# A change to a kernel

A Trainium2 kernel in raw Bass. Each change is traced through the code before it is run; then its result is given, and at the end why.

## The inputs

From the reference program:

~~~python
D_MODEL = 2048
BATCH = 1
SEQ = 512
DEPTH = 1
DEC_BATCH = 8
DEC_SEQ = 1
PAST_LEN = 2048
PAGE_SIZE = 128
HEAD_DIM = 128
N_HEADS = D_MODEL // HEAD_DIM
N_KV_HEADS = 4
KV_GROUP = N_HEADS // N_KV_HEADS
ATT_WIDTH = N_HEADS * HEAD_DIM
KV_WIDTH = N_KV_HEADS * HEAD_DIM
IDX_HEADS = 16
IDX_DIM = 128
IDX_SCALE = (IDX_HEADS * IDX_DIM) ** -0.5
TOPK_MAX = 256
Q_BLOCK = 128
POOL_WINDOWS = (2, 4, 8, 16)
POOL_GROUPS = 4
POOL_WIDTH = D_MODEL // 2
POOL_GROUP_DIM = POOL_WIDTH // POOL_GROUPS
POOL_STATE = max(POOL_WINDOWS) - 1
ROPE_THETA = 10000.0
EPS = 1e-6
IN_SIZES = (ATT_WIDTH, KV_WIDTH, KV_WIDTH, IDX_HEADS * IDX_DIM, IDX_DIM, IDX_HEADS,
            ATT_WIDTH, POOL_WIDTH, POOL_WIDTH, D_MODEL, D_MODEL)
IN_WIDTH = sum(IN_SIZES)
kernel_name = 'dsa_pool_gated_hybrid_step'
_drawn_inputs = setup_inputs
def setup_inputs(seed: int = 0) -> dict:
    key = jax.random.key(seed)
    ks = jax.random.split(key, 20)
    f = jnp.float32
    n_pages = PAST_LEN // PAGE_SIZE
    n_used = DEC_BATCH * n_pages
    n_pool = n_used + max(n_used // 4, 1)
    def nrm(k, shape, s):
        return jax.random.normal(k, shape, f) * s
    page_table = jax.random.permutation(ks[8], n_pool)[:n_used].reshape(DEC_BATCH, n_pages).astype(jnp.int32)
    return {
        'x_prompt': nrm(ks[0], (BATCH, SEQ, D_MODEL), 1.0),
        'x_sample': nrm(ks[1], (DEC_BATCH, DEC_SEQ, D_MODEL), 1.0),
        'c_prompt': nrm(ks[2], (BATCH, D_MODEL), 1.0),
        'c_sample': nrm(ks[3], (DEC_BATCH, D_MODEL), 1.0),
        'cache_k': nrm(ks[4], (DEPTH, n_pool, PAGE_SIZE, N_KV_HEADS, HEAD_DIM), 1.0),
        'cache_v': nrm(ks[5], (DEPTH, n_pool, PAGE_SIZE, N_KV_HEADS, HEAD_DIM), 1.0),
        'cache_kidx': nrm(ks[6], (DEPTH, n_pool, PAGE_SIZE, IDX_DIM), 1.0),
        'state_pool': nrm(ks[7], (DEPTH, DEC_BATCH, POOL_STATE, POOL_WIDTH), 1.0),
        'page_table': page_table,
        'g_norm': 1.0 + nrm(ks[9], (DEPTH, D_MODEL), 0.01),
        'w_ada': nrm(ks[10], (DEPTH, D_MODEL, 3 * D_MODEL), 0.5 * D_MODEL ** -0.5),
        'b_ada': nrm(ks[11], (DEPTH, 3 * D_MODEL), 0.01),
        'w_in': nrm(ks[12], (DEPTH, D_MODEL, IN_WIDTH), D_MODEL ** -0.5),
        'w_pool': nrm(ks[13], (DEPTH, POOL_GROUPS, POOL_GROUP_DIM, POOL_GROUP_DIM), POOL_GROUP_DIM ** -0.5),
        's_pool': 1.0 + nrm(ks[14], (DEPTH, POOL_WIDTH), 0.1),
        'w_a_proj': nrm(ks[15], (DEPTH, ATT_WIDTH, D_MODEL), ATT_WIDTH ** -0.5),
        'w_b_proj': nrm(ks[16], (DEPTH, POOL_WIDTH, D_MODEL), POOL_WIDTH ** -0.5),
        'w_out': nrm(ks[17], (DEPTH, D_MODEL, D_MODEL), D_MODEL ** -0.5),
        'g_final': 1.0 + nrm(ks[18], (D_MODEL,), 0.01),
    }
def setup_inputs(seed=0):
    import zlib
    import numpy as np
    out = dict(_drawn_inputs(seed))
    spreads = {}
    factors = {'g_norm': 5.916, 'b_ada': 4.969, 'g_final': 5.658}
    for name, (base, spread) in spreads.items():
        noise = np.random.default_rng([zlib.crc32(name.encode()), seed]).standard_normal(out[name].shape)
        drawn = base * np.exp(spread * noise) if base else spread * noise
        out[name] = __import__('jax').numpy.asarray(drawn.astype(out[name].dtype))
    for name, factor in factors.items():
        out[name] = (out[name] * factor).astype(out[name].dtype)
    return out
~~~

## The kernel

This version passes the check below. Parts that the changes do not touch are left out, as marked.

~~~python
from contextlib import ExitStack
import numpy as np
import concourse.bass as bass
import concourse.mybir as mybir
F32 = mybir.dt.float32
F32R = mybir.dt.float32r
BF16 = mybir.dt.bfloat16
U32 = mybir.dt.uint32
I32 = mybir.dt.int32
ALU = mybir.AluOpType
ACT = mybir.ActivationFunctionType
AX = mybir.AxisListType
P = 128
D = 2048
KT = D // P
SEQ = 512
NB = 8
TOK = SEQ + NB
HALF = TOK // 2
HEADS = 16
KVH = 4
# ... lines 22 to 28 left out
EPS = 1e-6
ATT_SCALE = P ** -0.5
IDX_SCALE = (HEADS * P) ** -0.5
MASKED = -1e30
TAKEN = -3e38
C_Q, C_K, C_V, C_QI, C_KI, C_WI = 0, 2048, 2560, 3072, 5120, 5248
C_GA, C_U, C_GB, C_MA, C_MB = 5264, 7312, 8336, 9360, 11408
CHUNKS = 4 * NB
# ... lines 37 to 43 stand in the diff
RING_SEM = [RING_AT[u] % STAGES for u in range(ADA_UNITS)]
RING_USE = [RING_SEM[:u].count(RING_SEM[u]) for u in range(ADA_UNITS)]
STAGE_ADA = [RING_SEM.count(i) for i in range(STAGES)]
Q_A, Q_B, Q_C, Q_D, Q_E, Q_F1, Q_F2, Q_G, Q_END = 0, 9, 13, 29, 37, 53, 61, 69, 77
N_A, N_B, N_C, N_D, N_E, N_F1, N_F2, N_G = 0, 9, 11, 27, 35, 51, 59, 67
OFF = [0, 128, 384, 768, 1280]
S_AT = [(0, 0), (1, 0), (0, 128), (2, 0)]
PT_AT = {(qb, kb): sum(4 - k for k in range(kb)) + qb - kb for kb in range(4) for qb in range(kb, 4)}
# ... lines 52 to 60 left out
    at = 0
    def enter(self, i, first, per):
        self.base += self.k
        self.at = self.base + (i - first) * per
# ... lines 65 to 68 left out
        self.at, self.k = self.base, 0
ROW_GROUPS = (slice(0, 5, 4), slice(1, 2, 1), slice(2, 3, 1), slice(3, 4, 1))
def build(nc, t, out):
# ... lines 72 to 78 left out
    def at(name, off, shape, dt=F32):
        size = int(np.prod(shape[1:])) * (2 if dt == BF16 else 4)
        assert off + size <= 229368 - BASE, (name, off, size)
        return nc.alloc_sbuf_tensor_at(name, shape, dt, offset=BASE + off)
    act_hi = at("act_hi", 0, [P, KT, TOK], F32R)
    act_lo = at("act_lo", 33280, [P, KT, TOK], F32R)
# ... lines 85 to 89 left out
    ident = at("ident", A0, [P, P])
    misc = at("misc", A0 + 768, [P, 512])
    qSm = at("qSm", A0 + 2816, [P, 528])
    sgaS = at("sgaS", A0 + 5376, [P, HEADS, NB])
    attS = at("attS", A0 + 5888, [P, HEADS, NB])
    A1 = A0 + 6400
    xs = at("xs", A1, [NB, D])
    scoreS = at("scoreS", A1, [NB, PAST + 8])
    ys = at("ys", A1, [NB, D])
    A2 = A1 + 8256
# ... lines 100 to 106 stand in the diff
    wiW = at("wiW", A2 + 2048, [P, KT, 32])
    mA = at("mA", TAIL, [P, KT, 9])
    mB = at("mB", TAIL + 576, [P, KT, 9])
    tri = at("tri", TAIL + 1152, [P, P])
    rows_cs = at("rows_cs", TAIL + 1664, [P, P])
    rows_cp = at("rows_cp", TAIL + 2176, [16, P])
    rows_b = at("rows_b", TAIL + 2688, [48, P])
    rows_gs = at("rows_gs", TAIL + 3200, [24, P])
    A3 = A2 + 128
    cosT = at("cosT", A3 + 8192, [P, TOK])
    sinT = at("sinT", A3 + 10272, [P, TOK])
    kiT = at("kiT", A3 + 12352, [P, TOK])
    accS = at("accS", A3 + 14432, [P, 1280])
    reluP = at("reluP", A3 + 19552, [P, 1280])
    qiT = [at(f"qiT{p}", A3 + 24672 + 2080 * p, [P, TOK]) for p in range(2)]
    swp = at("swp", A3 + 28832, [P, TOK])
    ebuf = at("ebuf", A3 + 30912, [P, TOK])
    wiT = at("wiT", A3 + 32992, [HEADS, TOK])
    kT = at("kT", A2, [P, KVH, TOK])
# ... lines 126 to 130 left out
    silu_ga = at("silu_ga", BG, [P, HEADS, TOK])
    ktok = at("ktok", A3 + 52224, [P, 4, 512])
    stok = at("stok", A3 + 60416, [NB, 2, 512])
    vT = [at(f"vT{p}", A3 + 64512 + 2080 * p, [P, TOK]) for p in range(2)]
# ... lines 135 to 137 left out
    qiS = at("qiS", A3 + 71232, [P, 288])
    eye8 = at("eye8", A3 + 72384, [HEADS, P])
# ... lines 140 to 148 left out
    pool_hi = at("pool_hi", A2, [P, 8, TOK], F32R)
    pool_lo = at("pool_lo", A2 + 16640, [P, 8, TOK], F32R)
    big1 = at("big1", A2, [P, KT, TOK])
    big2 = at("big2", A2 + 33280, [P, KT, TOK])
    Z0 = A2 + 33280
# ... lines 154 to 158 left out
    pooled = at("pooled", Z0 + 21760, [P, 2, TOK])
# ... lines 160 to 162 left out
    Z = A2 + 66560
    e_back = at("e_back", Z, [P, TOK])
    s_back = at("s_back", Z + 2080, [P, TOK])
# ... lines 166 to 170 left out
    ksel = [at("ksel0", Z + 5216, [P, 2, 512]), at("ksel1", A2 + 12 * 2080, [P, 2, 512])]
    vsel = [at("vsel0", Z + 9312, [P, 2, 512]), at("vsel1", A2 + 14 * 2080, [P, 2, 512])]
    rowf = at("rowf", A1, [NB, 6, 256])
    kselT = at("kselT", A1, [P, KVH, 256])
    pS = at("pS", A1 + 4096, [P, 256])
    pST = at("pST", A1 + 5120, [P, 64])
    oS = at("oS", A1 + 5376, [P, P])
    att_stage = [at(f"att_stage{s}", Z + 5216 + 2048 * s if s < 4 else A1 + 2048 * (s - 4), [P, SEQ])
# ... lines 179 to 181 left out
    gate_unit = [at("gate_unit0", Z + 5216, [P, 2048]), at("gate_unit1", A1, [P, 2048])]
    gate_row = at("gate_row", TAIL + 1664, [NB + 1, 512])
    yrow = at("yrow", A2, [P, 4, D])
    sm = at("sm", Z, [P, KT, 32])
    gate_p = at("gate_p", A2 + 33280, [P, D])
    gate_s = at("gate_s", A2 + 41472, [NB, D])
    gfin = at("gfin", A2 + 49664, [P, D])
    xch = at("xch", A2 + 57856, [P, 4, 512])
# ... lines 190 to 211 left out
    qiS_rows = qiS[:].rearrange("p (r x) -> p r x", x=144)[:, :, 0:P].rearrange("p r (j c) -> p r j c", c=32)
    vS = misc[:, 480:512].rearrange("p (k b) -> p k b", b=NB)
    acc = [ctx.enter_context(nc.psum_tensor(f"acc{p}", [P, 2, 512], F32)) for p in range(2)]
    ps = ctx.enter_context(nc.psum_tensor("ps", [P, 4, 512], F32))
# ... lines 216 to 218 left out
    att_dram = nc.dram_tensor("att_dram", (HEADS, P, SEQ), F32).ap()
# ... lines 220 to 224 left out
    unit_done = [sem(f"unit_done{p}") for p in range(2)]
    acc_free = [sem(f"acc_free{p}") for p in range(2)]
    S = sem
    ksel_new, ksel_landed = ([sem(f"ksel_{n}{p}") for p in range(2)] for n in ("new", "landed"))
    vsel_new, vsel_landed = ([sem(f"vsel_{n}{p}") for p in range(2)] for n in ("new", "landed"))
    w_in, w_ada, w_a, w_b, w_out = (t[n][0] for n in ("w_in", "w_ada", "w_a_proj", "w_b_proj", "w_out"))
    def cols(w, c):
        return w[:, bass.ds(c, P)].rearrange("(k p) n -> p k n", p=P)
    def quarter(w, kq, c):
        return w[kq * 512:(kq + 1) * 512, bass.ds(c, 512)].rearrange("(k p) n -> p k n", p=P)
    def wi_rows(j):
        return acc[1][32 * j:32 * j + HEADS, :, 0:HALF]
# ... lines 237 to 240 left out
    def _(sp):
        def load(q, p, src, first=False):
            if not first:
                sp.wait_ge(lo_ready[p], q - 1 + p)
            k, n = src.shape[1], src.shape[2]
            dst = raw[p][:, 0:k * n].rearrange("p (k n) -> p k n", n=n)
            sp.dma_start(dst, src).then_inc(raw_landed[p], 16)
        def load_ada(u):
# ... lines 249 to 258 stand in the diff
                load(Q_A + 1, 0, cols(w_in, C_QI), first=True)
            if u == LATE + 2:
                sp.wait_ge(S("ring_done"), RING_LAST[1] + 1)
                load(Q_A, 1, cols(w_in, C_KI), first=True)
            load_ada(u)
            if u == 0:
                sp.dma_start(xs[:], t["x_sample"].rearrange("b s d -> (b s) d")).then_inc(S("xs_landed"), 16)
# ... lines 266 to 271 left out
        sp.dma_start(wiW[:], w_in[:, C_WI:C_WI + 32].rearrange("(k p) n -> p k n", p=P)
                     ).then_inc(S("tables_landed"), 16)
        load(Q_A + 1, 1, cols(w_in, C_QI + P))
        sp.wait_ge(S("ring_done"), ADA_UNITS)
        sp.dma_start(cosT[:], t["k_cos"]).then_inc(S("rope_landed"), 16)
        sp.dma_start(sinT[:], t["k_sin"]).then_inc(S("rope_landed"), 16)
        with sp.Fori(1, 8) as i:
            load(Q_A + 1 + i, 0, cols(w_in, C_QI + 256 * i))
            load(Q_A + 1 + i, 1, cols(w_in, C_QI + P + 256 * i))
        for j in range(8):
            load(Q_B + j // 2, j % 2, cols(w_in, C_K + P * j))
        sp.wait_ge(S("ki_tok_ready"), 1)
        sp.dma_start(out["kidx_p"].rearrange("(t p) d -> p t d", p=P), kitok[:]).then_inc(S("out_front"), 16)
        sp.dma_start(out["kidx_s"], kistok[:]).then_inc(S("out_front"), 16)
        load(Q_C, 0, cols(w_in, C_Q))
        load(Q_C, 1, cols(w_in, C_GA))
        sp.wait_ge(S("kv_evac"), 8)
        sp.dma_start(out["k_p"].rearrange("(t p) d -> p t d", p=P), ktok[:]).then_inc(S("out_front"), 16)
        sp.dma_start(out["v_p"].rearrange("(t p) d -> p t d", p=P), vtok[:]).then_inc(S("out_front"), 16)
        sp.wait_ge(S("stok_ready"), 1)
        sp.dma_start(out["k_s"], stok[:, 0, :]).then_inc(S("out_front"), 16)
        sp.dma_start(out["v_s"], stok[:, 1, :]).then_inc(S("out_front"), 16)
        with sp.Fori(1, HEADS) as h:
            load(Q_C + h, 0, cols(w_in, C_Q + P * h))
            load(Q_C + h, 1, cols(w_in, C_GA + P * h))
        load(Q_D, 0, cols(w_in, C_U))
        load(Q_D, 1, cols(w_in, C_U + P))
        load(Q_D + 1, 0, cols(w_in, C_GB))
        load(Q_D + 1, 1, cols(w_in, C_GB + P))
        sp.wait_ge(S("att_stored"), HEADS * 16)
        sp.wait_ge(S("front_done"), 1)
        sp.dma_start(wpool[:], t["w_pool"][0].rearrange("g (c p) d -> p g c d", p=P)).then_inc(S("pool_landed"), 16)
        sp.dma_start(state[:], t["state_pool"][0].rearrange("b s c -> (b s) c")).then_inc(S("pool_landed"), 16)
        sp.dma_start(out["pool_s"][:, 0:STATE - 1, :], t["state_pool"][0, :, 1:STATE, :]).then_inc(S("out_pool"), 16)
        for g in range(4):
            if g:
                load(Q_D + 2 * g + 1, 0, cols(w_in, C_GB + 256 * g))
                load(Q_D + 2 * g + 1, 1, cols(w_in, C_GB + 256 * g + P))
            if g < 3:
                load(Q_D + 2 * g + 2, 0, cols(w_in, C_U + 256 * g + 256))
                load(Q_D + 2 * g + 2, 1, cols(w_in, C_U + 256 * g + 256 + P))
            else:
                load(Q_E, 0, cols(w_in, C_MB))
                load(Q_E, 1, cols(w_b, 0))
# ... lines 316 to 319 left out
        with sp.Fori(Q_E + 1, Q_F1) as q:
            load(q, 0, cols(w_in, P * q + (C_MB - P * Q_E)))
            load(q, 1, cols(w_b, P * q - P * Q_E))
        load(Q_F1, 0, cols(w_in, C_MA))
        load(Q_F1, 1, cols(w_in, C_MA + P))
        with sp.Fori(1, 8) as i:
            load(Q_F1 + i, 0, cols(w_in, C_MA + 256 * i))
            load(Q_F1 + i, 1, cols(w_in, C_MA + 256 * i + P))
        load(Q_F2, 0, cols(w_a, 0))
        load(Q_F2, 1, cols(w_a, P))
# ... lines 330 to 344 left out
        for n in range(2, 2 * 8):
            load(Q_F2 + n // 2, n % 2, cols(w_a, P * n))
# ... lines 347 to 349 left out
            c, part = divmod(n - 4, 3)
            if n >= 4 and part < 2:
                load_gate_unit(4 * c + 2 * part)
                load_gate_unit(4 * c + 2 * part + 1)
            if n >= 7 and part == 0:
# ... lines 355 to 357 left out
        for kq in range(2):
            load(Q_G, kq, quarter(w_out, kq, 0))
# ... lines 360 to 363 left out
        for kq in range(2, 4):
            sp.wait_ge(S("sample_used"), kq - 1)
            load(Q_G + 1, kq - 2, quarter(w_out, kq, 0))
# ... lines 367 to 375 left out
        for c in range(1, 4):
            for kq in range(4):
                sp.wait_ge(S("sample_used"), 4 * c + kq - 1)
                load(Q_G + 2 * c + kq // 2, kq % 2, quarter(w_out, kq, 512 * c))
# ... lines 380 to 389 left out
    def _(pool):
        def low_part(p, a, b):
            return nc.gpsimd.tensor_tensor(wlo[p][:, a:b], raw[p][:, a:b], whi[p][:, a:b].bitcast(F32), ALU.subtract)
        def lo(q, p, n=2048):
            pool.wait_ge(hi_ready[p], q + p)
            for part in range(3):
                low_part(p, part * n // 4, (part + 1) * n // 4)
            low_part(p, 3 * n // 4, n).then_inc(lo_ready[p], 1)
        pool.wait_ge(S("ring_done"), RING_LAST[4] + 1)
# ... lines 399 to 408 stand in the diff
                pool.wait_ge(S("si_T"), u - 2)
# ... lines 410 to 419 stand in the diff
                gather(u)
            lo(Q_B + (j + 2) // 2, j % 2)
        gather(CHUNKS - 1)
# ... lines 423 to 432 stand in the diff
            pool.wait_ge(S("attn_pv"), h)
            value_head(h)
        lo(Q_D, 1)
        with pool.Fori(Q_D + 1, Q_E) as q:
            lo(q, 0)
            lo(q, 1)
        with pool.Fori(Q_E, Q_F1) as q:
# ... lines 440 to 444 left out
            lo(q, 1, n=1024)
        lo(Q_F1, 0)
        lo(Q_F1, 1)
# ... lines 448 to 458 left out
        for n in range(1, 2 * (Q_F2 - Q_F1) + 1):
            lo(Q_F1 + (n + 1) // 2, (n + 1) % 2)
# ... lines 461 to 466 left out
        with pool.Fori(Q_F2 + 1, Q_G) as q:
            lo(q, 0)
            lo(q, 1)
        with pool.Fori(Q_G, Q_END) as q:
            lo(q, 0)
            lo(q, 1)
    @block.scalar
    def _(act):
        def hi(q, p, first=False, n=2048):
            act.wait_ge(raw_landed[p], 16 * (q + p))
            if not first:
                act.wait_ge(unit_done[p], q)
            nc.scalar.copy(whi[p][:, 0:n], raw[p][:, 0:n]).then_inc(hi_ready[p], 1)
# ... lines 480 to 483 left out
        for dst, src in (
                         (rows_cs[:], t["c_sample"].rearrange("b (t p) -> (b t) p", p=P)),
                         (rows_cp[:], t["c_prompt"].rearrange("b (t p) -> (b t) p", p=P)),
                         (ident[:], t["k_ident"]),
# ... lines 488 to 511 left out
        def mod_rows(c):
            act.wait_ge(S("ring_done"), 4 * (c + 1))
# ... lines 514 to 532 left out
        act.wait_ge(S("ring_done"), RING_LAST[2] + 1)
        hi(Q_A + 1, 0, first=True)
        mod_rows(2)
        act.wait_ge(S("ring_done"), RING_LAST[3] + 1)
        hi(Q_A, 1, first=True)
# ... lines 538 to 553 left out
        hi(Q_A + 1, 1)
        hi(Q_A + 2, 0)
        hi(Q_A + 2, 1)
        relu_scores(0, first=True)
        with act.Fori(1, 8) as i:
            hi(Q_A + 2 + i, 0)
            relu_scores(2 * i - 1)
            hi(Q_A + 2 + i, 1)
            relu_scores(2 * i)
        def chunk_keys(u):
            act.wait_ge(S("si_T"), u + 1)
            if u >= 4:
                act.wait_ge(S("si_qk"), u // 4)
            nc.scalar.copy(kiTc[u % 4][:].rearrange("p (c r) -> p r c", r=4),
                           ps[:, 2, :].rearrange("p (r c) -> p r c", r=4)).then_inc(S("si_ka"), 1)
        def block_relu(n, width=512):
            act.wait_ge(S("si_qk"), 2 * n + 2 if n < 4 else 9)
            if n:
                act.wait_ge(S("si_hr"), n)
            nc.scalar.activation(reluS[:, 0:width], ps[:, 3, 0:width], ACT.Relu).then_inc(S("si_relu"), 1)
        def chunks_of_tile(j):
            for u in range(4 * j - 4, 4 * j):
                if u and u % NB == 0:
                    block_relu(u // NB - 1)
                chunk_keys(u)
        relu_scores(15)
        hi(Q_B + 1, 0)
        act.wait_ge(S("idx_acc"), HEADS)
        for j in range(1, 8):
# ... lines 583 to 594 stand in the diff
            act.wait_ge(unit_done[1], q + 1)
            if not first:
                act.wait_ge(S("sga_ready"), h)
            nc.scalar.activation(halves(ebuf[:]), accv[1], ACT.Exp, scale=-1.0).then_inc(S("ega_ready"), 1)
            act.wait_ge(S("nm_ready"), h + 1)
            for b in range(4):
                bank, c = S_AT[b]
# ... lines 602 to 610 left out
        with act.Fori(1, HEADS) as h:
            body_c(h)
        act.wait_ge(S("attn_T"), HEADS)
        nc.scalar.copy(probT[:, 0:512], ps[:, 0, :]).then_inc(S("pt_act"), 1)
        act.wait_ge(S("attn_evac"), HEADS)
        act.dma_start(att_dram[HEADS - 1], silu_ga[:, HEADS - 1, 0:SEQ]).then_inc(S("att_stored"), 16)
        for g in range(4):
            q = Q_D + 2 * g
            hi(q + 1, 0)
            hi(q + 1, 1)
            if g == 0:
                act.wait_ge(S("att_stored"), HEADS * 16)
                act.wait_ge(S("front_done"), 1)
            for j in range(2):
                act.wait_ge(unit_done[j], q + 2)
# ... lines 626 to 628 left out
                hi(q + 2, j)
# ... lines 630 to 632 left out
        def merge_b(j, first=False, n=1024):
            q = Q_E + j
            hi(q + 1, 0)
            if not first:
                act.wait_ge(S("smb_ready"), j)
            nc.scalar.activation(halves(e_back[:]), accv[0], ACT.Exp, scale=-1.0).then_inc(acc_free[0], 1)
            hi(q + 1, 1, n=n)
        merge_b(0, first=True)
        with act.Fori(1, KT - 1) as j:
# ... lines 642 to 644 left out
        def att_high(k):
            act.wait_ge(stage_landed[k % STAGES], 16 * (STAGE_ADA[k % STAGES] + k // STAGES + 1))
            nc.scalar.copy(act_hi[:, k, 0:SEQ], att_stage[k % STAGES][:])
            nc.scalar.copy(act_hi[:, k, SEQ:TOK], attS[:, k, :]).then_inc(S("att_hi_ready"), 1)
# ... lines 649 to 651 left out
        for n in range(2 * (Q_F2 - Q_F1) + 1):
# ... lines 653 to 666 left out
            if n:
                q, p = Q_F1 + (n - 1) // 2, (n - 1) % 2
                hi(q + 1, p)
                if n > 1:
                    act.wait_ge(S("sma_ready"), n - 1)
                nc.scalar.activation(halves(e_back[:]), accv[p], ACT.Exp, scale=-1.0).then_inc(acc_free[p], 1)
# ... lines 673 to 682 left out
        with act.Fori(Q_F2, Q_G - 1) as q:
            hi(q + 1, 0)
            hi(q + 1, 1)
        hi(Q_G, 0)
        for k in range(KT):
            if k < 12:
                act.wait_ge(S("act_spent"), 3 + k // 4 + 1)
            elif k == 12:
                hi(Q_G, 1)
            act.wait_ge(S("m_ready"), k + 1)
            nc.scalar.copy(act_hi[:, k, :], big2[:, k, :]).then_inc(S("m_hi_ready"), 1)
        def out_squares(c, first=False, final=False):
            for q in (Q_G + 2 * c, Q_G + 2 * c + 1):
                if not (final and q == Q_END - 1):
                    hi(q + 1, 0)
                    hi(q + 1, 1)
# ... lines 699 to 720 left out
        with act.Fori(1, 3) as c:
# ... lines 722 to 724 left out
    def _(dve):
# ... lines 726 to 759 left out
        dve.wait_ge(S("xs_T"), 1)
        v.tensor_copy(H[:, :, SEQ:TOK], xsT).then_inc(S("xs_ready"), 1)
# ... lines 762 to 780 left out
        def modulate(g):
# ... lines 782 to 788 left out
            step(v.tensor_tensor(H[:, ks, SEQ:TOK], H[:, ks, SEQ:TOK], mA[:, ks, 1:9], ALU.mult))
            step(v.tensor_tensor(H[:, ks, SEQ:TOK], H[:, ks, SEQ:TOK], mB[:, ks, 1:9], ALU.add))
# ... lines 791 to 802 left out
        def rope(q, p, fills, dst, ready, ready_n, src=None, freed=None, split=None):
            src = accv[p] if src is None else src
            freed = p if freed is None else freed
            dve.wait_ge(unit_done[p], q + 1)
            v.tensor_tensor(halves(dst), src, halves(cosT[:]), ALU.mult)
            v.tensor_tensor(halves(swp[0:64, :]), src[64:128], halves(sinT[64:128, :]), ALU.mult)
            v.tensor_tensor(halves(swp[64:128, :]), src[0:64], halves(sinT[0:64, :]), ALU.mult
                            ).then_inc(acc_free[freed], 1)
            dve.wait_ge(acc_free[freed], fills + 1)
# ... lines 812 to 818 left out
        dve.wait_ge(unit_done[0], Q_A + 1)
# ... lines 820 to 824 left out
        last.then_inc(acc_free[1], 1)
# ... lines 826 to 851 left out
        dve.wait_ge(unit_done[0], Q_A + 1)
# ... lines 853 to 855 left out
        dve.wait_ge(S("ki_T"), 1)
# ... lines 857 to 875 left out
        def kv_rows(j):
# ... lines 877 to 879 left out
            v.tensor_copy(dst[:, :, c:c + P], ps[:, 0, :].rearrange("p (t d) -> p t d", d=P)
                          ).then_inc(S("kv_evac"), 1)
# ... lines 882 to 884 left out
        for j in range(8):
# ... lines 886 to 890 left out
            else:
                dve.wait_ge(unit_done[p], q + 1)
                dve.wait_ge(S("kv_T"), j - 1)
                v.tensor_copy(vS[:, j - 4, :], acc[p][:, 1, SEQ - HALF:HALF])
                v.tensor_copy(halves(vT[p][:]), accv[p]).then_inc(S("kv_ready"), 1)
# ... lines 896 to 909 left out
        dve.wait_ge(S("stok_T"), 1)
        v.tensor_copy(stok[:, 0, :], ps[0:NB, 0, :])
        v.tensor_copy(stok[:, 1, :], ps[0:NB, 2, :]).then_inc(S("stok_ready"), 1)
# ... lines 913 to 924 left out
        def body_c(h, first=False):
            q = Q_C + h
            rope(q, 0, N_C + h, qT[:], S("q_ready"), h + 1)
            kv = h // 4
# ... lines 929 to 953 left out
            v.tensor_tensor(halves(silu_ga[:, h, :]), accv[1], halves(ebuf[:]), ALU.mult).then_inc(acc_free[1], 1)
            dve.wait_ge(acc_free[1], N_C + h + 1)
            v.tensor_copy(sgaS[:, h, :], silu_ga[:, h, SEQ:TOK]).then_inc(S("sga_ready"), 1)
# ... lines 957 to 973 left out
        dve.wait_ge(S("attn_evac"), HEADS)
        dve.wait_ge(S("att_stored"), HEADS * 16)
# ... lines 976 to 978 left out
        for g, w in enumerate(WINDOWS):
            for p in range(2):
                j = 2 * g + p
                dve.wait_ge(unit_done[p], Q_D + 2 * g + 1)
# ... lines 983 to 986 left out
                v.tensor_copy(ext[p][:, :, 15:16], acc[p][:, 1, SEQ - HALF:HALF].unsqueeze(2)).then_inc(acc_free[p], 1)
# ... lines 988 to 1012 left out
            for p in range(2):
# ... lines 1014 to 1019 left out
                v.tensor_tensor(halves(e_back[:]), accv[p], halves(e_back[:]), ALU.mult).then_inc(acc_free[p], 1)
                dve.wait_ge(acc_free[p], N_D + 2 * g + 2)
# ... lines 1022 to 1029 left out
        with dve.Fori(0, KT) as j:
# ... lines 1031 to 1033 left out
            dve.wait_ge(acc_free[0], N_E + j + 1)
# ... lines 1035 to 1040 left out
            dve.wait_ge(unit_done[1], Q_E + j + 1)
            v.tensor_tensor(halves(big2[:, j, :]), accv[1], halves(s_back[:]), ALU.mult).then_inc(acc_free[1], 1)
# ... lines 1043 to 1062 left out
        for n in range(2 * (Q_F2 - Q_F1) + 1):
# ... lines 1064 to 1074 left out
            if n:
                i, p = (n - 1) // 2, (n - 1) % 2
                dve.wait_ge(acc_free[p], N_F1 + i + 1)
# ... lines 1078 to 1111 left out
        for j in range(KT):
            i, p = j // 2, j % 2
            if j == KT - 1:
# ... lines 1115 to 1118 left out
                v.tensor_copy(sm[:, 0:KT - 1, 0:NB], big2[:, 0:KT - 1, SEQ:TOK]).then_inc(S("sm_ready"), 1)
                for k in range(12):
                    m_low(k)
            dve.wait_ge(unit_done[p], Q_F2 + i + 1)
            v.tensor_tensor(halves(big1[:, j, :]), accv[p], halves(big1[:, j, :]), ALU.mult).then_inc(acc_free[p], 1)
            dve.wait_ge(acc_free[p], N_F2 + i + 1)
            v.tensor_tensor(big2[:, j, :], big1[:, j, :], big2[:, j, :], ALU.add).then_inc(S("m_ready"), 1)
            c, part = divmod(j - 3, 3)
# ... lines 1127 to 1131 left out
            if j >= 3 and part == 2 and c < 4:
# ... lines 1133 to 1138 left out
        v.tensor_copy(sm[:, KT - 1, 0:NB], big2[:, KT - 1, SEQ:TOK]).then_inc(S("sm_ready"), 1)
# ... lines 1140 to 1165 left out
        out_rows(0, 3, unit_done[1], Q_G + 2)
# ... lines 1167 to 1183 left out
        def final_rows(i):
            out_rows(3, i, *((S("y_mm"), 10 + i) if i < 3 else (unit_done[1], Q_END)))
        def later_rows(c, final=False):
# ... lines 1187 to 1193 left out
            else:
                out_rows(c, 1, S("y_mm"), 3 * c + 2)
                out_rows(c, 2, S("y_mm"), 3 * c + 3)
                out_rows(c, 3, unit_done[1], Q_G + 2 * c + 2)
        with dve.Fori(1, 3) as c:
# ... lines 1199 to 1204 left out
    def _(pe):
        mm = nc.tensor.matmul
        def tile(q, p, fills, kt=KT, hi_=act_hi, lo_=act_lo, parts=None, free=True, between=None,
                 early=None, spent=False, ks=range(KT), dst=None, hi_first=False):
            if free:
                pe.wait_ge(acc_free[p], fills)
            dst = acc[p] if dst is None else dst
            if hi_first:
                pe.wait_ge(hi_ready[p], q + p)
                for k in range(KT):
                    for x in (hi_, lo_):
                        for a in range(2):
                            mm(dst[:, a, 0:HALF], whi[p][:, k * P:(k + 1) * P], x[:, k, a * HALF:(a + 1) * HALF],
                               start=(k == 0 and x is hi_), stop=False)
                pe.wait_ge(lo_ready[p], q + p)
                for k in range(KT):
                    for a in range(2):
                        last = mm(dst[:, a, 0:HALF], wlo[p][:, k * P:(k + 1) * P], hi_[:, k, a * HALF:(a + 1) * HALF],
                                  start=False, stop=(k == KT - 1))
                last.then_inc(unit_done[p], 1)
                return
            if early is None:
                pe.wait_ge(lo_ready[p], q + p)
            else:
                pe.wait_ge(S("lo_early"), early)
            for k in ks[0:kt]:
                if early is not None and k == 8:
                    pe.wait_ge(lo_ready[p], q + p)
                if parts is not None:
                    pe.wait_ge(parts, k + 1)
                wh, wl = whi[p][:, k * P:(k + 1) * P], wlo[p][:, k * P:(k + 1) * P]
                for n, (w, x) in enumerate(((wh, hi_), (wh, lo_), (wl, hi_))):
                    for a in range(2):
                        last = mm(dst[:, a, 0:HALF], w, x[:, k, a * HALF:(a + 1) * HALF],
                                  start=(k == 0 and n == 0), stop=(k == kt - 1 and n == 2))
                if k == kt - 1:
                    last.then_inc(unit_done[p], 1)
                elif spent and k % 4 == 3:
                    last.then_inc(S("act_spent"), 1)
                if between is not None and k % 4 == 3:
                    between(k // 4)
        def cond_unit(u):
            c = u // 4
            pe.wait_ge(stage_landed[RING_SEM[u]], 16 * (RING_USE[u] + 1))
            for k in range(4):
                last = mm(acc[(c + 1) % 2][32 * k:32 * k + 32, 0, :], cWide[:, 4 * (u % 4) + k, :],
                          ring[RING_AT[u]][:, k * 512:(k + 1) * 512],
                          start=(u % 4 == 0), stop=(u % 4 == 3))
            last.then_inc(S("ring_done"), 1)
        def index_key(a, b):
            tile(Q_A, 1, N_A, parts=S("act_lo_ready"), free=False, ks=range(a, b), dst=ps[:, 2:4, :])
        def first_query(g):
            tile(Q_A + 1, 0, N_A + 1, parts=S("act_lo_ready"), free=False, ks=range(4 * g, 4 * g + 4), dst=ps)
        tr = nc.tensor.transpose
        pe.wait_ge(S("tables_landed"), 11 * 16)
        tr(ps[:, 0, 0:128], rows_cs[:], ident[:])
        tr(ps[:, 1, 0:16], rows_cp[:], ident[0:16, 0:16])
        tr(ps[:, 1, 16:64], rows_b[:], ident[0:48, 0:48])
        tr(ps[:, 1, 64:88], rows_gs[:], ident[0:24, 0:24]).then_inc(S("rows_T"), 1)
        pe.wait_ge(S("cT_ready"), 1)
        def mod_columns(c):
# ... lines 1266 to 1268 left out
            part, g = divmod(ADA_CHUNKS[c], 4)
            if g >= 2:
                pe.wait_ge(S("H_ready"), 4 * g - 7)
            for m in range(4):
                last = mm(modT[g][:, part, m, :], modb[c % 2][:, m * P:(m + 1) * P], sum4, start=True, stop=True)
            last.then_inc(S("mod_T"), 1)
        def wi_product(r):
# ... lines 1276 to 1280 left out
            for a in range(2):
                for j in range(4):
                    k = 4 * r + j
                    last = mm(acc[1][32 * j:32 * j + 32, a, 0:HALF], wiW[:, k, :], H[:, k, a * HALF:(a + 1) * HALF],
                              start=(r == 0), stop=(r == 3))
            if r == 3:
                last.then_inc(unit_done[0], 1)
        def sample_columns_T():
            pe.wait_ge(S("xs_ready"), 1)
            for k in range(KT):
                last = tr(xsT[:, k, :], xs[:, k * P:(k + 1) * P], ident[0:NB, 0:NB])
            last.then_inc(S("xs_T"), 1)
        def token_columns(i):
# ... lines 1294 to 1297 left out
            for k in range(KT):
                last = tr(ps[:, k // 4, (k % 4) * P:(k % 4 + 1) * P], x_tok[:, i, k * P:(k + 1) * P], ident[:])
# ... lines 1300 to 1329 left out
        first_query(3)
        def score(h, p):
            pe.wait_ge(S("qi_ready"), h + 1)
            pe.wait_ge(S("idx_relu"), h)
            for b in (1, 2, 3):
                for n, (x, y) in enumerate(((0, 0), (0, 1), (1, 0))):
                    last = mm(ps[:, b - 1, 0:(b + 1) * P], qis[p][:, x, (b - 1) * P:b * P], kis[:, y, 0:(b + 1) * P],
# ... lines 1337 to 1356 stand in the diff
        with pe.Fori(2, 8) as i:
            tile(Q_A + 1 + i, 0, N_A + 1 + i)
            score(2 * i - 1, 1)
            tile(Q_A + 1 + i, 1, N_A + 1 + i)
            score(2 * i, 0)
        def kv_transpose(j):
            pe.wait_ge(S("kv_ready"), j + 1)
            if j:
                pe.wait_ge(S("kv_evac"), j)
            src = kT[:, j, :] if j < 4 else vT[j % 2][:]
            for b in range(4):
                last = tr(ps[:, 0, b * P:(b + 1) * P], src[:, b * P:(b + 1) * P], ident[:])
            last.then_inc(S("kv_T"), 1)
        def chunk_transpose(u):
# ... lines 1371 to 1373 left out
            for r in range(4):
                last = tr(ps[:, 2, r * P:(r + 1) * P], kib[u % 3][:, r * P:(r + 1) * P], ident[:])
            last.then_inc(S("si_T"), 1)
        def round_scores(k):
            n, r = divmod(k, 2)
            pe.wait_ge(S("si_ka"), 4 * k + 4)
            if r == 0 and n:
                pe.wait_ge(S("si_relu"), n)
            for j in range(4):
                last = mm(ps[32 * j:32 * j + 32, 3, :], qiS[:, 128 * r + 32 * j:128 * r + 32 * j + 32], kiTc[j][:],
                          start=(r == 0), stop=(r == 1))
            last.then_inc(S("si_qk"), 1)
        def block_sum(n, width=512):
            pe.wait_ge(S("si_relu"), n + 1)
            if n:
                pe.wait_ge(S("si_q"), n)
            mm(ps[0:NB, 1, 0:width], wiD, reluS[:, 0:width], start=True, stop=True).then_inc(S("si_hr"), 1)
        def chunk_stages(u):
            if u == 0:
                pe.wait_ge(S("idx_relu"), HEADS)
                pe.wait_ge(S("wiD_ready"), 1)
            if u and u % 4 == 0:
                round_scores(u // 4 - 1)
            if u > 8 and u % 8 == 1:
                block_sum(u // 8 - 1)
            if u < CHUNKS:
                chunk_transpose(u)
        for j in range(8):
            if j >= 6:
                pe.wait_ge(S("kv_ready"), j - 1)
            tile(Q_B + j // 2, j % 2, N_B + j // 2, free=j < 6,
                 between=(lambda s: chunk_stages(4 * j - 4 + s)) if j else None)
            if j == 0:
                score(15, 1)
# ... lines 1408 to 1430 stand in the diff
                last = tr(ps[:, n // 4, (n % 4) * P:(n % 4 + 1) * P],
                          prob[:, OFF[qb] + kb * P:OFF[qb] + (kb + 1) * P], ident[:])
            last.then_inc(S("attn_T"), 1)
        def values(hp1):
            pe.wait_ge(S("pt_act"), hp1)
            pe.wait_ge(S("pt_dve"), hp1)
            pe.wait_ge(S("vcur_ready"), hp1)
            for kb in range(4):
                n = PT_AT[kb, kb]
                last = mm(ps[:, 3, kb * P:512], vcur[:, kb, :], probT[:, n * P:(n + 4 - kb) * P],
                          start=(kb == 0), stop=(kb == 3))
            last.then_inc(S("attn_pv"), 1)
        def logits(h):
            pe.wait_ge(S("q_ready"), h + 1)
            for b in range(4):
                bank, c = S_AT[b]
                o = ps[:, bank, c:c + (b + 1) * P]
                last = mm(o, qT[:, b * P:(b + 1) * P],
# ... lines 1449 to 1455 stand in the diff
            transpose_prob(h)
            tile(Q_C + h, 1, N_C + h)
            values(h)
# ... lines 1459 to 1465 stand in the diff
            tr(ps[0:STATE, p, 128:256], ub[p][:, 16 + SEQ - STATE:16 + SEQ], ident[:])
            tr(ps[0:NB, p, 256:384], ext[p][:, :, 15], ident[:]).then_inc(S("u_T"), 1)
        for g in range(4):
            q = Q_D + 2 * g
            for p in range(2):
                j = 2 * g + p
# ... lines 1472 to 1478 stand in the diff
                    pe.wait_ge(S("u_tok_ready"), j - 1)
                tr(ps[:, p, 0:NB * STATE], state[:, j * P:(j + 1) * P], ident[0:120, 0:120]).then_inc(S("state_T"), 1)
                if p:
                    last_rows(j - 1)
            for p in range(2):
                j = 2 * g + p
                tile(q + 1, p, N_D + 2 * g + 1)
# ... lines 1486 to 1490 left out
                for a in range(2):
                    for c in range(2):
                        last = mm(ps[:, 2 + a, 0:HALF], wpool[:, g, c, p * P:(p + 1) * P],
# ... lines 1494 to 1498 left out
        with pe.Fori(1, KT) as j:
            tile(Q_E + j, 0, N_E + j, early=j + 1)
            tile(Q_E + j, 1, N_E + j, kt=8, hi_=pool_hi, lo_=pool_lo)
        def row_numbers():
            pe.wait_ge(S("rowf_ready"), 1)
            for hf in range(2):
                last = tr(ps[:, 3, hf * NB:(hf + 1) * NB], rowf[:, 5, hf * P:(hf + 1) * P], ident[0:NB, 0:NB])
            last.then_inc(S("rowf_T"), 1)
        def keys_T(b):
            pe.wait_ge(ksel_landed[b % 2], 32 * (b // 2 + 1))
            for kv in range(KVH):
                for hf in range(2):
                    last = tr(ps[:, kv // 2, (kv % 2) * 256 + hf * P:(kv % 2) * 256 + (hf + 1) * P],
                              ksel[b % 2][:, hf, kv * P:(kv + 1) * P], ident[:])
            last.then_inc(S("sa_T"), 1)
        def sample_logits(b):
            pe.wait_ge(S("sa_ka"), b + 1)
            pe.wait_ge(S("sa_kd"), b + 1)
            for kv in range(KVH):
                last = mm(ps[32 * kv:32 * kv + 32, 2, 0:256], qSm[:, 64 * b + 16 * kv:64 * b + 16 * kv + 32],
                          kselT[:, kv, :], start=True, stop=True)
            last.then_inc(S("sa_qk"), 1)
        def sample_prob_T(b):
            pe.wait_ge(S("sa_prob"), b + 1)
            for hf in range(2):
                last = tr(ps[:, 2, 256 + hf * P:256 + (hf + 1) * P], pS[:, hf * P:(hf + 1) * P], ident[:])
            last.then_inc(S("sa_pT"), 1)
        def sample_values(b):
# ... lines 1527 to 1533 left out
            for hf in range(2):
                for kv in range(KVH):
                    last = mm(ps[32 * kv:32 * kv + 32, 3, 64:192], pST[:, 16 * hf + 4 * kv:16 * hf + 4 * kv + 32],
                              vsel[b % 2][:, hf, kv * P:(kv + 1) * P], start=(hf == 0), stop=(hf == 1))
            last.then_inc(S("sa_pv"), 1)
        def sample_columns(b):
            pe.wait_ge(S("sa_o"), b + 1)
            tr(ps[:, 3, 256:384], oS[:], ident[:]).then_inc(S("sa_oT"), 1)
        def sample_steps(n, part):
            if part == 1 and n == 4:
                row_numbers()
            if part == 1 and 0 <= n - 6 < NB:
                sample_prob_T(n - 6)
            if part == 2 and 0 <= n - 6 < NB:
                sample_values(n - 6)
            if part == 2 and 0 <= n - 5 < NB:
                keys_T(n - 5)
            if part == 3 and 0 <= n - 6 < NB:
                sample_columns(n - 6)
            if part == 3 and 0 <= n - 5 < NB:
                sample_logits(n - 5)
        tile(Q_F1, 0, N_F1, hi_first=True)
        for n in range(1, 2 * (Q_F2 - Q_F1)):
            tile(Q_F1 + n // 2, n % 2, N_F1 + n // 2, between=lambda part: sample_steps(n, part), spent=(n == 15))
        def gate_product(u):
# ... lines 1559 to 1563 left out
            for k in range(4):
                last = mm(ps[32 * k:32 * k + 32, 0, :], gate_wide[:, 4 * (u % 4) + k, :],
                          gate_unit[u % 2][:, k * 512:(k + 1) * 512], start=(u % 4 == 0), stop=(u % 4 == 3))
            last.then_inc(S("gate_used"), 1)
        def gate_sum(c):
# ... lines 1569 to 1571 left out
            mm(ps[0:NB + 1, 1, :], sum4, gate_part[:], start=True, stop=True).then_inc(S("gate_summed"), 1)
        def gate_steps(n, quarter_done):
            c, part = divmod(n - 3, 3)
            if n < 3 or c >= 4:
                return
            if part < 2 and quarter_done in (1, 3):
                gate_product(4 * c + 2 * part + quarter_done // 2)
            if part == 2 and quarter_done == 1:
                gate_sum(c)
        tile(Q_F2, 0, N_F2, parts=S("att_split"))
        for n in range(1, 2 * 8):
            tile(Q_F2 + n // 2, n % 2, N_F2 + n // 2, between=lambda part: gate_steps(n, part), spent=(n == 15))
        def sample_sum(c):
            pe.wait_ge(S("srow_ready"), c + 1)
            mm(acc[0][0:NB + 1, 1, :], sum4, srow[:], start=True, stop=True).then_inc(S("srow_mm"), 1)
        def out_chunk(c, first=False, final=False):
# ... lines 1588 to 1593 left out
            for kq, i in products:
# ... lines 1595 to 1597 left out
                if kq == 0:
# ... lines 1599 to 1602 left out
                    elif i in (0, 4):
                        pe.wait_ge(acc_free[0], N_G)
# ... lines 1605 to 1607 left out
                for kk in range(4):
                    k = 4 * kq + kk
                    if i == 4:
                        last = mm(acc[0][32 * kk:32 * kk + 32, 0, :], sm[:, k, :], raw[p][:, kk * 512:(kk + 1) * 512],
# ... lines 1612 to 1618 left out
                    for n, (x, w) in enumerate(trio):
                        last = mm(ps[:, i, :], x, w, start=(k == 0 and n == 0), stop=(k == KT - 1 and n == 2))
# ... lines 1621 to 1627 left out
                if i == order[-1]:
                    last.then_inc(unit_done[p], 1)
        out_chunk(0, first=True)
        with pe.Fori(1, 3) as c:
# ... lines 1632 to 1634 left out
_INS = ['x_prompt', 'x_sample', 'c_prompt', 'c_sample', 'cache_k', 'cache_v', 'cache_kidx', 'state_pool', 'page_table',
        'g_norm', 'w_ada', 'b_ada', 'w_in', 'w_pool', 's_pool', 'w_a_proj', 'w_b_proj', 'w_out', 'g_final']
_OUTS = [('y_p', (SEQ, D), (1, SEQ, D)), ('y_s', (NB, D), (NB, 1, D)),
         ('k_p', (SEQ, 512), (1, 1, SEQ, KVH, P)), ('v_p', (SEQ, 512), (1, 1, SEQ, KVH, P)),
         ('kidx_p', (SEQ, P), (1, 1, SEQ, P)), ('pool_p', (STATE, PW), (1, 1, STATE, PW)),
         ('k_s', (NB, 512), (1, NB, 1, KVH, P)), ('v_s', (NB, 512), (1, NB, 1, KVH, P)),
# ... lines 1641 to 1669 left out
~~~

## The check

Each version is built for the chip and then run in the instruction-level simulator with its race detector on. The run must end, and the outputs must be finite and agree with the reference within bounds. A version can fail by a data race, a semaphore race, a deadlock, NaN or inf, wrong values, a read of memory that it has not written, or a refusal by the build. The simulator fills memory that was never written with NaN and refuses most reads of bytes that still belong to an earlier tile.

## Change 1, to the kernel above

~~~diff
--- before.py
+++ after.py
@@ -37,7 +37,7 @@
 ADA_CHUNKS = [4, 0, 5, 1, 6, 2, 7, 3]
 RING = 6
 ADA_UNITS = 4 * len(ADA_CHUNKS)
-LATE, LATE_RING = 10, 4
+LATE, LATE_RING = 10, 5
 RING_AT = [u % RING if u < LATE else RING + (u - LATE) % LATE_RING for u in range(ADA_UNITS)]
 RING_LAST = [max(u for u in range(ADA_UNITS) if RING_AT[u] == i) for i in range(RING)]
 STAGES = 8
@@ -100,7 +100,7 @@
     TAIL = A2 + 78336
     ring = [at(f"ring{i}", 66560 + 8192 * i, [P, 2048]) for i in range(RING)]
     x_tok = at("x_tok", A2 + 8192, [P, 4, D])
-    ring += [at(f"ring{RING + i}", A2 + 8192 + 8192 * i, [P, 2048]) for i in range(LATE_RING)]
+    ring += [at(f"ring{RING + i}", A1 if i == 0 else A2 + 8192 * i, [P, 2048]) for i in range(LATE_RING)]
     H = at("H", A2 + 40960, [P, KT, TOK])
     modb = [at(f"modb{c}", A2 + 74240 + 2048 * c, [P, 512]) for c in range(2)]
     cWide = at("cWide", A2, [P, KT, 32])
@@ -249,10 +249,15 @@
             former = [v for v in range(u) if RING_AT[v] == RING_AT[u]]
             if former:
                 sp.wait_ge(S("ring_done"), former[-1] + 1)
+            shared = [v for v in range(u) if RING_SEM[v] == RING_SEM[u]]
+            if shared:
+                sp.wait_ge(S("ring_done"), shared[-1] + 1)
             sp.dma_start(ring[RING_AT[u]][:].rearrange("p (k n) -> p k n", n=512),
                          quarter(w_ada, u % 4, 512 * ADA_CHUNKS[u // 4])).then_inc(stage_landed[RING_SEM[u]], 16)
         for u in range(ADA_UNITS):
             if u == LATE:
+                sp.wait_ge(S("xs_T"), 1)
+            if u == LATE + 1:
                 sp.wait_ge(S("xT_done"), 4)
             if u == LATE + 1:
                 sp.wait_ge(S("ring_done"), RING_LAST[0] + 1)
@@ -399,10 +404,6 @@
         lo(Q_A + 1, 0)
         pool.wait_ge(S("ring_done"), RING_LAST[5] + 1)
         lo(Q_A, 1)
-        with pool.Fori(Q_A + 1, Q_B) as q:
-            lo(q, 1)
-            lo(q + 1, 0)
-        lo(Q_B, 1)
         kx = t["cache_kidx"][0].rearrange("n (g r) d -> (n g) (r d)", r=4)
         def gather(u):
             if u >= 3:
@@ -410,10 +411,17 @@
             nc.gpsimd.indirect_dma_start(
                 kib[u % 3][:], None, kx, bass.IndirectOffsetOnAxis(ap=pgr[:, u:u + 1], axis=0),
                 bounds_check=kx.shape[0] - 1, oob_is_err=False).then_inc(S(f"kib_landed{u % 3}"), 16)
+        lo(Q_A + 1, 1)
         pool.wait_ge(S("pgr_ready"), 1)
         pool.wait_ge(S("act_lo_ready"), KT)
+        pool.wait_ge(unit_done[0], Q_A + 1)
         for u in range(3):
             gather(u)
+        lo(Q_A + 2, 0)
+        with pool.Fori(Q_A + 2, Q_B) as q:
+            lo(q, 1)
+            lo(q + 1, 0)
+        lo(Q_B, 1)
         lo(Q_B + 1, 0)
         for j in range(1, 8):
             for u in range(4 * j - 1, 4 * j + 3):
@@ -423,10 +431,10 @@
         def value_head(h):
             nc.gpsimd.tensor_copy(vcur[:], vtok[:, :, (h // 4) * P:(h // 4) * P + P] if isinstance(h, int) else
                                   vtok[:, :, bass.ds((h // 4) * P, P)]).then_inc(S("vcur_ready"), 1)
+        lo(Q_C + 1, 0)
         pool.wait_ge(S("kv_evac"), 8)
         pool.wait_ge(S("si_hr"), 5)
         value_head(0)
-        lo(Q_C + 1, 0)
         with pool.Fori(1, HEADS) as h:
             lo(Q_C + h, 1)
             lo(Q_C + h + 1, 0)
@@ -583,12 +591,13 @@
             chunks_of_tile(j)
             hi(Q_B + 1 + j // 2, j % 2)
         chunks_of_tile(8)
+        hi(Q_C + 1, 0)
         block_relu(3)
         block_relu(4, width=1)
         def body_c(h, first=False):
             q = Q_C + h
-            hi(q + 1, 0)
             if not first:
+                hi(q + 1, 0)
                 act.wait_ge(S("attn_T"), h)
                 nc.scalar.copy(probT[:, 0:512], ps[:, 0, :]).then_inc(S("pt_act"), 1)
             hi(q + 1, 1)
@@ -1337,20 +1346,23 @@
                               start=(n == 0), stop=(n == 2))
             last.then_inc(S("idx_mm"), 1)
         tile(Q_A + 1, 1, N_A + 1, hi_first=True)
-        pe.wait_ge(acc_free[0], N_A + 2)
-        pe.wait_ge(S("ki_ready"), 1)
-        for b in (1, 2, 3):
-            tr(ps[:, 3, (b - 1) * 16:b * 16], wiT[:, b * P:(b + 1) * P], ident[0:HEADS, 0:HEADS])
-        mm(ps[:, 3, 48:56], eye8[:], wiT[:, SEQ:TOK], start=True, stop=True)
-        tr(ps[0:NB, 1, 0:P], kiT[:, SEQ:TOK], ident[:])
-        for b in range(4):
-            last = tr(ps[:, 0, b * P:(b + 1) * P], kiT[:, b * P:(b + 1) * P], ident[:])
-        last.then_inc(S("ki_T"), 1)
+        def key_columns():
+            pe.wait_ge(acc_free[0], N_A + 2)
+            pe.wait_ge(S("ki_ready"), 1)
+            for b in (1, 2, 3):
+                tr(ps[:, 3, (b - 1) * 16:b * 16], wiT[:, b * P:(b + 1) * P], ident[0:HEADS, 0:HEADS])
+            mm(ps[:, 3, 48:56], eye8[:], wiT[:, SEQ:TOK], start=True, stop=True)
+            tr(ps[0:NB, 1, 0:P], kiT[:, SEQ:TOK], ident[:])
+            for b in range(4):
+                last = tr(ps[:, 0, b * P:(b + 1) * P], kiT[:, b * P:(b + 1) * P], ident[:])
+            last.then_inc(S("ki_T"), 1)
         def first_score(part):
-            if part == 1:
+            if part == 0:
+                key_columns()
+            if part == 2:
                 pe.wait_ge(S("ki_tok_ready"), 1)
                 score(0, 0)
-        tile(Q_A + 2, 0, N_A + 2, between=first_score)
+        tile(Q_A + 2, 0, N_A + 2, between=first_score, free=False)
         score(1, 1)
         tile(Q_A + 2, 1, N_A + 2)
         score(2, 0)
@@ -1408,23 +1420,26 @@
             else:
                 kv_transpose(j - 1)
         tile(Q_C, 0, N_C, between=lambda s: chunk_stages(CHUNKS - 4 + s))
-        chunk_stages(CHUNKS)
-        kv_transpose(7)
-        chunk_stages(CHUNKS + 1)
-        pe.wait_ge(S("si_relu"), 4)
-        for r in range(2):
-            for j in range(4):
-                last = mm(ps[32 * j:32 * j + 32, 3, 0:1], qiS[:, 128 * r + 32 * j:128 * r + 32 * j + 32],
-                          kiT[:, SEQ + 4 * r + j:SEQ + 4 * r + j + 1], start=(r == 0), stop=(r == 1))
-        last.then_inc(S("si_qk"), 1)
-        pe.wait_ge(S("kv_evac"), 8)
-        for kv in range(KVH):
-            tr(ps[0:NB, 0, kv * P:(kv + 1) * P], kT[:, kv, SEQ:TOK], ident[:])
-        for kv in range(KVH):
-            last = tr(ps[0:NB, 2, kv * P:(kv + 1) * P], vS[:, kv, :], ident[:])
-        last.then_inc(S("stok_T"), 1)
-        block_sum(4, width=1)
-        pe.wait_ge(S("stok_ready"), 1)
+        def index_rest(part):
+            if part == 0:
+                chunk_stages(CHUNKS)
+                kv_transpose(7)
+            if part == 1:
+                chunk_stages(CHUNKS + 1)
+                pe.wait_ge(S("si_relu"), 4)
+                for r in range(2):
+                    for j in range(4):
+                        last = mm(ps[32 * j:32 * j + 32, 3, 0:1], qiS[:, 128 * r + 32 * j:128 * r + 32 * j + 32],
+                                  kiT[:, SEQ + 4 * r + j:SEQ + 4 * r + j + 1], start=(r == 0), stop=(r == 1))
+                last.then_inc(S("si_qk"), 1)
+            if part == 2:
+                pe.wait_ge(S("kv_evac"), 8)
+                for kv in range(KVH):
+                    tr(ps[0:NB, 0, kv * P:(kv + 1) * P], kT[:, kv, SEQ:TOK], ident[:])
+                for kv in range(KVH):
+                    last = tr(ps[0:NB, 2, kv * P:(kv + 1) * P], vS[:, kv, :], ident[:])
+                last.then_inc(S("stok_T"), 1)
+                block_sum(4, width=1)
         def transpose_prob(hp1):
             pe.wait_ge(S("prob_ready"), hp1)
             for (qb, kb), n in PT_AT.items():
@@ -1449,7 +1464,8 @@
                           kT[:].rearrange("p k n -> p (k n)")[:, bass.ds((h // 4) * TOK, (b + 1) * P)]
                           if not isinstance(h, int) else kT[:, h // 4, 0:(b + 1) * P], start=True, stop=True)
             last.then_inc(S("attn_qk"), 1)
-        tile(Q_C, 1, N_C)
+        tile(Q_C, 1, N_C, between=index_rest)
+        pe.wait_ge(S("stok_ready"), 1)
         logits(0)
         with pe.Fori(1, HEADS) as h:
             tile(Q_C + h, 0, N_C + h)
@@ -1459,7 +1475,6 @@
             logits(h)
         tile(Q_D, 0, N_D)
         transpose_prob(HEADS)
-        values(HEADS)
         def last_rows(j):
             p = j % 2
             pe.wait_ge(S("u_ready"), j + 1)
@@ -1472,7 +1487,7 @@
                 if j >= 2:
                     tile(q, p, N_D + 2 * g)
                 if j == 0:
-                    tile(q, 1, N_D)
+                    tile(q, 1, N_D, between=lambda part: values(HEADS) if part == 0 else None)
                     pe.wait_ge(S("pool_landed"), 32)
                     pe.wait_ge(S("attn_evac"), HEADS)
                 if j >= 2:
~~~

### Trace

1. Hunks in order.
- Constants: `LATE_RING` 4 to 5, which changes `RING_AT`, `RING_SEM`, `RING_USE`, `STAGE_ADA`.
- Buffers: ring slot 6 moves to `A1`; slots 7 to 10 lie at `A2 + 8192*i`.
- SP: `load_ada` gains a wait for units that share a semaphore; `u == LATE` waits `xs_T`, `u == LATE + 1` waits `xT_done`.
- Pool: the first three gathers into `kib` move to before `lo(Q_A + 2, 0)`, with a wait on `unit_done[0]`.
- Pool: `lo(Q_C + 1, 0)` moves ahead of the `kv_evac` and `si_hr` waits.
- ACT: `hi(Q_C + 1, 0)` moves from `body_c(0)` to before `block_relu(3)`.
- PE: the key transposes become `key_columns` inside tile (Q_A+2, 0), now `free=False`; `score(0, 0)` moves to part 2.
- PE: the index tail becomes `index_rest` inside tile (Q_C, 1).
- PE: `values(HEADS)` moves into tile (Q_D, 1).

2. Ring space. Slots 7 to 10 cover A2+8192 to A2+40960, and `H` begins at A2+40960. Slot 6 takes 8192 bytes at `A1`, where A2 is A1+8256. Both fit, with no growth in the total.

3. Ring reuse. Units 0 to 9 use slots 0..5, 0..3. Units 10, 11, 12, 13, 14 use slots 6, 7, 8, 9, 10, then unit 15 uses slot 6 again. `RING_SEM` for slots 8, 9, 10 is 0, 1, 2, shared with the early slots. Could two DMAs be in flight on one semaphore, the hazard the Trainium skill's DMA page warns of? Unit 12 has shared units 0 and 6, and it waits `ring_done` 7. Unit 14 shares with 2 and 8 and waits 9. Unit 31 (slot 7) waits for unit 26. Each earlier unit was consumed after its own DMA had landed, so `sp.wait_ge(S("ring_done"), shared[-1] + 1)` settles it.

4. Slot 6 over `xs`. The `xs` load is issued at u = 0, and `xs_T` is incremented on the last transpose that reads `xs`. Unit 10 waits for it. Slots 7 and up overlap `x_tok`, and unit 11 waits `xT_done` 4 first. Any other reader of `xs` is in left-out lines.

5. Early gathers. The sequence of `lo` calls is unchanged: (Q_A+1,1), (Q_A+2,0), then q = 2..8 giving (q,1), (q+1,0), then (Q_B,1). The new wait, `unit_done[0]` at 1, is met by `wi_product(3)`. The printed units before that need only `lo(Q_A+1, 0)` and `lo(Q_A, 1)`, both earlier on Pool. The address of `kib` and the producer of `pgr_ready` are left out, so no fault can be charged there.

6. `key_columns` and `free=False`. Tile (Q_A+2, 0) writes `acc[0]` without waiting `acc_free[0]` at 2. Is something still in `acc[0]`? The first query went to `ps` (`dst=ps`), so the previous content of `acc[0][:, 0, :]` is ADA chunk 7, since (7+1)%2 = 0. Its row evacuation feeds `modb`, which `mod_columns` consumes before the modulation that `first_query(3)` depends on. Inside, `key_columns` waits `acc_free[0]` at 2 and `ki_ready` before overwriting `ps`. No conflict shows in the printed lines.

7. Moved `hi(Q_C + 1, 0)` on ACT. With Q_C = 13 this is q = 14, p = 0. It waits `raw_landed[0]` at 16*14 = 224 and `unit_done[0]` at 14. The second is met by tile (Q_C, 0), which precedes `index_rest`. Who makes the first true? Loads on p = 0 start at q = 1, so load q brings the count to 16q, and 224 is the load of (Q_C+1, 0). On SP that load is the first trip of `with sp.Fori(1, HEADS) as h:`. Directly before it in the SP stream stand `sp.wait_ge(S("kv_evac"), 8)`, then `sp.wait_ge(S("stok_ready"), 1)` and two stores. The diff does not touch those lines. So ACT now needs `stok_ready` before it can go on to `block_relu(3)`.

8. What does `stok_ready` need? DVE waits `stok_T` 1, copies `stok`, and increments `stok_ready`. `stok_T` is raised in `index_rest` part 2. PE runs the parts in order, so part 1 must be issued in full first. Part 1 begins with `chunk_stages(CHUNKS + 1)`, that is u = 33. Since 33 > 8 and 33 % 8 = 1, it calls `block_sum(3)`, whose first line is `pe.wait_ge(S("si_relu"), n + 1)`, a wait for 4. The explicit `pe.wait_ge(S("si_relu"), 4)` follows as well.

9. How many `si_relu` increments exist when ACT reaches the moved line? `chunks_of_tile` calls `block_relu(u // NB - 1)` at u = 8, 16 and 24, giving n = 0, 1, 2. The last, at u = 24, falls in `chunks_of_tile(7)`. `chunks_of_tile(8)` covers u = 28 to 31 and adds none. The count is 3. The fourth comes from `block_relu(3)`, which now stands after `hi(Q_C + 1, 0)`.

10. The cycle in full: ACT in `hi(14, 0)` waits for SP's load; SP waits `stok_ready`; DVE waits `stok_T`; PE waits `si_relu` 4 in `block_sum(3)`; ACT would supply it only after `hi(14, 0)`. Is there an escape? `raw_landed[0]` has no other printed source on that trip, and the SP lines from `load(Q_C, 0, ...)` to the loop are all printed. In the earlier order `block_relu(3)` and `block_relu(4)` preceded this `hi`, so `stok_T` could be reached. The cycle depends on no timing.

11. Pool at that point. `lo(Q_C, 1)` is issued at j = 7, before `gather(31)`, so tile (Q_C, 1) does start and PE reaches part 1. Pool then stops in `lo(Q_C + 1, 0)` waiting `hi_ready[0]` 14, a further victim of the same cycle.

12. Remaining places. `values(HEADS)` at part 0 of tile (Q_D, 1) waits `pt_act`, `pt_dve` and `vcur_ready`. ACT supplies `pt_act` after `attn_T`, raised by `transpose_prob(HEADS)` before that tile. Pool issues the last `value_head` before `lo(Q_D, 1)`, so that order holds. `block_sum(4)` waits `si_relu` 5, which depends on `si_qk` 9 from part 1; that would be sound but for the cycle.

13. Weighing. The cycle of step 10 is certain on every schedule and stands wholly in printed lines. Ring, gather and PSUM moves show no earlier fault, though `kib` placement stays unseen. The forecast is that ACT, SP, DVE and PE stop around the end of the index scores and the run never ends.

Verdict before the run: it deadlocks (chance of passing: 3 in 100).

### Result

The version failed with a data race.

~~~text
PsumBankConflict: PSUM bank conflict (core 0): PE WRITE(acc1) and the earlier DVE READ(acc1) both use PSUM bank 2, partitions 0-31, and nothing orders them: the earlier instruction is DVE instruction #406 and engine PE is only synchronized with DVE instructions through #389.
Prior Instruction I-2743 : DVE TensorCopy out=[dt.float32@vT1_110_set:[[520, 128], [1, 520]]] in=[dt.float32@acc1_set:[[1024, 128], [512, 2], [1, 260]]]  update:S[kv_ready]++1
Current Instruction I-6327 :  PE Matmult wait:S[lo_ready1]>=14 out=[dt.float32@acc1_set:[[1024, 128], [1, 260]]] in=[dt.float32r@act_hi_49_set:[[8320, 128], [1, 260]], dt.float32r@whi1_55_set:[[2048, 128], [1, 128]]] start_tensor_calc=True stop_tensor_calc=False tile_size=(128, 128) tile_position=(0, 0) 
~~~

## Trying a fix

The message pairs PE's first matmul of `tile(Q_C, 1, ...)` (`lo_ready1` 13 + 1 = 14) with DVE's copy of `acc[1]` into `vT1`, which raises `kv_ready`. The V tiles are not released through `acc_free`: with `N_B` 9, the tiles j = 1 and 3 bring `acc_free[1]` to 11, so waiting for `N_C` = 11 ignores the copies of j = 5 and 7. Formerly `kv_transpose(7)` waited `kv_ready` 8 before that tile; `index_rest` part 0 does so after its first four k. The wait must precede the tile, while the transposes can stay inside. `tile(Q_C, 0)` remains covered by `kv_transpose(6)`. Separately, step 10's cycle is real: `hi(Q_C + 1, 0)` needs a load behind `stok_ready`, which needs `block_relu(3)`; so that `hi` must follow the block relus.

~~~diff
--- before.py
+++ after.py
@@ -592,7 +592,7 @@
             hi(Q_B + 1 + j // 2, j % 2)
         chunks_of_tile(8)
-        hi(Q_C + 1, 0)
         block_relu(3)
         block_relu(4, width=1)
+        hi(Q_C + 1, 0)
         def body_c(h, first=False):
             q = Q_C + h
@@ -1465,4 +1465,5 @@
                           if not isinstance(h, int) else kT[:, h // 4, 0:(b + 1) * P], start=True, stop=True)
             last.then_inc(S("attn_qk"), 1)
+        pe.wait_ge(S("kv_ready"), 8)
         tile(Q_C, 1, N_C, between=index_rest)
         pe.wait_ge(S("stok_ready"), 1)
~~~

Count 8 of `kv_ready` is DVE's j = 7 copy, so PE writes `acc[1]` after it; that copy needs only tile j = 7 and transposes already issued. With both block relus first, `si_relu` reaches 4 and 5 without the load, `stok_ready` follows, and SP can feed `hi(Q_C + 1, 0)`. Left-out DVE lines and the later move of `values(HEADS)` could still hide a fault, but the printed waits cover them. Chance of passing: 80 in 100.

The patched version passed the check.

The run confirms that the patched version passes the check; it was not run on a chip. The added wait cures the race. The reordered `hi` gives up one early ACT step of the change, and no run tested either hunk alone. "so that `hi` must follow the block relus" is too strong: `stok_T` is raised before `block_sum(4, width=1)`, so by the printed lines only `block_relu(3)` has to come first, and `load(Q_C + 1, 0, ...)` could instead precede SP's `stok_ready` wait. "the printed waits cover them" was a guess about left-out lines.

## Why change 1 failed

The deciding rule, from the PSUM page of the Trainium skill, is that a TensorE write and a VectorE read of one bank and quadrant must be ordered. Before the change the wait inside `kv_transpose(7)`, which PE issued ahead of the tile, gave that order.

For the second fault the rule is that an engine's in-order wait must not precede an increment that its own producer needs; `block_relu(3)` formerly came first.

On the chip, by that page, an overlap raises `PSUM_COLLISION` and mostly gives the reader wrong data; an overwrite before the copy would lose V. How often the timing meets it is not run.

The trace in hindsight. No step visited the first accumulator write of tile (Q_C, 1). Step 11 says that tile (Q_C, 1) "does start" after checking only the weights, and step 13 says that the PSUM moves "show no earlier fault", which is false. Neither asked whether `pe.wait_ge(acc_free[p], fills)` frees `acc[1]`. The printed `free=j < 6` and `pe.wait_ge(S("kv_ready"), j - 1)` show that V tiles use another semaphore. Listing the waits inside the moved `kv_transpose(7)` would have shown the lost edge.

The cycle of steps 7 to 10 recounts correctly: 224 for `raw_landed[0]`, three `si_relu` increments, and SP held at `stok_ready`. It is a second fault by the printed lines, not shown by a run, because the check stopped first. The patched version lacks it, since `hi(Q_C + 1, 0)` follows both block relus. The ranking failed because the race sits at the tile's first matmul, before part 1 can block.

To carry over. When a block that contains waits is moved later in its engine's stream, list each wait in it and check whether any instruction that now comes before it relied on that wait. For a matmul tile, count which readers of its PSUM bank really increment the tile's own free semaphore.
